# A change to a kernel

A Trainium2 kernel in raw Bass. Each change is traced through the code before it is run; then its result is given, and at the end why.

## The inputs

From the reference program:

~~~python
D_MODEL = 1024
BATCH = 1
SEQ = 512
DEPTH = 1
DEC_BATCH = 1
DEC_SEQ = 32
PAST_LEN = 128
CHUNK = 64
Q_BLOCK = 128
H_A = 8
DH_A = 64
WA = H_A * DH_A
H_B = 8
DK_B = 64
DV_B = 128
QK_B = H_B * DK_B
V_B = H_B * DV_B
CONV_W = 4
CONV_DIM = 2 * QK_B + V_B
N_GROUPS = 4
EXPERTS_PER_GROUP = 8
N_EXPERTS = N_GROUPS * EXPERTS_PER_GROUP
TOP_K = 2
D_EXPERT = 512
MOE_BLOCK = 128
EPS = 1e-6
IN_SPLITS = (WA, WA, WA, H_A, QK_B, QK_B, V_B, H_B, H_B, V_B, D_MODEL, D_MODEL)
D_IN = 3 * WA + H_A + 2 * QK_B + V_B + 2 * H_B + V_B + 2 * D_MODEL
kernel_name = "fox_gdn_hier_moe_streaming_step"
_drawn_inputs = setup_inputs
def setup_inputs(seed: int = 0) -> dict:
    key = jax.random.key(seed)
    ks = jax.random.split(key, 32)
    f32 = jnp.float32
    L = DEPTH
    def nrm(k, shape, scale):
        return jax.random.normal(k, shape, f32) * scale
    def gain(k, shape):
        return 1.0 + 0.05 * jax.random.normal(k, shape, f32)
    dt = jnp.exp(jax.random.uniform(ks[13], (L, H_B), f32, math.log(0.001), math.log(0.1)))
    return {
        "x_prompt": nrm(ks[0], (BATCH, SEQ, D_MODEL), 1.0),
        "x_sample": nrm(ks[1], (DEC_BATCH, DEC_SEQ, D_MODEL), 1.0),
        "cache_fox_k": nrm(ks[2], (L, DEC_BATCH, PAST_LEN, H_A, DH_A), 1.0),
        "cache_fox_v": nrm(ks[3], (L, DEC_BATCH, PAST_LEN, H_A, DH_A), 1.0),
        "cache_fox_logf": jax.nn.log_sigmoid(1.0 + jax.random.normal(ks[4], (L, DEC_BATCH, PAST_LEN, H_A), f32)),
        "state_gdn": nrm(ks[5], (L, DEC_BATCH, H_B, DK_B, DV_B), 0.1),
        "state_gdn_conv": nrm(ks[6], (L, DEC_BATCH, CONV_W - 1, CONV_DIM), 1.0),
        "g_mix": gain(ks[7], (L, D_MODEL)),
        "w_in": nrm(ks[8], (L, D_MODEL, D_IN), D_MODEL ** -0.5),
        "b_f": 1.0 + 0.1 * jax.random.normal(ks[9], (L, H_A), f32),
        "g_qnorm": gain(ks[10], (L, DH_A)),
        "g_knorm": gain(ks[11], (L, DH_A)),
        "w_conv": nrm(ks[12], (L, CONV_W, CONV_DIM), CONV_W ** -0.5),
        "a_log": jnp.log(jax.random.uniform(ks[14], (L, H_B), f32, 1.0, 16.0)),
        "dt_bias": dt + jnp.log(-jnp.expm1(-dt)),
        "g_onorm": gain(ks[15], (L, DV_B)),
        "b_gate": nrm(ks[16], (L, 2 * D_MODEL), 0.1),
        "w_br_a": nrm(ks[17], (L, WA, D_MODEL), WA ** -0.5),
        "w_br_b": nrm(ks[18], (L, V_B, D_MODEL), V_B ** -0.5),
        "w_out": nrm(ks[19], (L, D_MODEL, D_MODEL), D_MODEL ** -0.5),
        "g_ffn": gain(ks[20], (L, D_MODEL)),
        "w_grp": nrm(ks[21], (L, D_MODEL, N_GROUPS), D_MODEL ** -0.5),
        "b_grp": nrm(ks[22], (L, N_GROUPS), 0.01),
        "w_exp": nrm(ks[23], (L, D_MODEL, N_EXPERTS), D_MODEL ** -0.5),
        "b_exp": nrm(ks[24], (L, N_EXPERTS), 0.01),
        "w_e1": nrm(ks[25], (L, N_EXPERTS, D_MODEL, D_EXPERT), D_MODEL ** -0.5),
        "w_e3": nrm(ks[26], (L, N_EXPERTS, D_MODEL, D_EXPERT), D_MODEL ** -0.5),
        "w_e2": nrm(ks[27], (L, N_EXPERTS, D_EXPERT, D_MODEL), D_EXPERT ** -0.5),
    }
def setup_inputs(seed=0):
    import zlib
    import numpy as np
    out = dict(_drawn_inputs(seed))
    spreads = {}
    factors = {'b_grp': 2.777, 'b_exp': 4.275}
    for name, (base, spread) in spreads.items():
        noise = np.random.default_rng([zlib.crc32(name.encode()), seed]).standard_normal(out[name].shape)
        drawn = base * np.exp(spread * noise) if base else spread * noise
        out[name] = __import__('jax').numpy.asarray(drawn.astype(out[name].dtype))
    for name, factor in factors.items():
        out[name] = (out[name] * factor).astype(out[name].dtype)
    return out
~~~

## The kernel

This version passes the check below. Parts that the changes do not touch are left out, as marked.

~~~python
from contextlib import ExitStack
import concourse.bass as bass
from concourse import mybir
DT = mybir.dt
F32, F32R, I32, U32 = DT.float32, DT.float32r, DT.int32, DT.uint32
ALU = mybir.AluOpType
ACT = mybir.ActivationFunctionType
AX = mybir.AxisListType
D = 1024
KD = D // 128
NS, NP = 32, 512
NT = NS + NP
# ... lines 13 to 41 left out
C_GB = C_GA + D
# ... lines 43 to 47 left out
class Marks:
    def __init__(self, sem, names):
        self.sem, self.at, self.made = sem, {n: i + 1 for i, n in enumerate(names)}, 0
    def mark(self, ins, name):
        self.made += 1
        assert self.at[name] == self.made, (name, self.at[name], self.made)
# ... lines 54 to 57 left out
    def __init__(self, eng, sem, start=0):
        self.eng, self.sem, self.n = eng, sem, start
# ... lines 60 to 95 left out
    def sem(self, name, ctx=None):
        s = self.nc.alloc_semaphore(name=name)
        if ctx is None:
            self.stage_sems.append(s)
        return s
# ... lines 101 to 114 left out
def build(nc, ins, outs):
    k = Kernel(nc, ins, outs)
    k.chains = {}
    with k.top:
        for which in ("vector", "scalar"):
# ... lines 120 to 124 left out
        k.table = nc.dram_tensor("token_rows", [NT, D], F32).ap()
        k.ytok = nc.dram_tensor("choice_rows", [4 * NT, D // 2], F32).ap()
# ... lines 127 to 132 left out
        rows = k.top.enter_context(ExitStack())
        with ExitStack() as mixer:
# ... lines 135 to 141 left out
            with ExitStack() as k.stream_ctx:
# ... lines 143 to 173 left out
                k.x = k.sb("x_rows", [128, 5, D], F32, rows)
# ... lines 175 to 178 left out
def start(k):
# ... lines 180 to 197 left out
    x = k.sb("x_in", [128, 5, D], F32, k.stage)
    k.junk = k.sb("nt_sq", [128, D], F32, k.stage)
    stat = k.sb("nt_stat", [128, 3, 5], F32, k.stage)
    xn = k.sb("nt_xn", [128, 2, D], F32, k.stage)
    g_mix = k.sb("g_mix_rows", [128, D], F32, k.stage)
    junk, rt, rr = k.junk, stat[:, 1], stat[:, 2]
# ... lines 204 to 206 left out
    gain, zeroed = k.sem("nt_gain"), k.sem("nt_zeroed")
    rms = k.sem("nt_rms")
    normed = k.sem("nt_normed")
    moved = k.sem("nt_moved")
    hi_done = k.sem("nt_hi")
    lo_done = k.sem("nt_lo")
    with nc.Block() as block:
        @block.vector
        def _(v):
# ... lines 216 to 231 left out
            def normalise(t):
                c0, n = TILES[t]
                v.wait_ge(rms, t + 1)
                c(nc.vector.reciprocal(rr[0:n, t:t + 1], rt[0:n, t:t + 1]))
                if t >= 2:
                    v.wait_ge(moved, t - 1)
                nc.vector.scalar_tensor_tensor(out=xn[0:n, t % 2, :], in0=x[0:n, t, :], scalar=rr[0:n, t:t + 1],
# ... lines 239 to 252 left out
        def _(g):
# ... lines 254 to 258 left out
            g.memset(k.first_stream.raw[:, 0], 0.0).then_inc(zeroed, 1)
# ... lines 260 to 278 left out
        def _(sp):
            for t, (c0, n) in enumerate(TILES):
                src = i["x_sample"][0] if t == 0 else i["x_prompt"][0, 128 * (t - 1):128 * t, :]
                sp.dma_start(x[0:n, t, :], src).then_inc(x_loaded[t], 16)
                if t == 0:
                    sp.dma_start(g_mix[:], i["g_mix"].broadcast_to([128, D])).then_inc(gain, 16)
            sp.wait_ge(zeroed, 1)
# ... lines 286 to 307 left out
        def _(a):
            c = k.chain(a, "scalar")
            a.wait_ge(early, 1)
            def squares(t):
                c0, n = TILES[t]
                a.wait_ge(x_loaded[t], 16)
                c(nc.scalar.activation(junk[0:n, :], x[0:n, t, :], ACT.Square, accum_out=stat[0:n, 0, t:t + 1]))
                nc.scalar.activation(rt[0:n, t:t + 1], stat[0:n, 0, t:t + 1], ACT.Sqrt, bias=k.eps[0:n, :],
                                     scale=1.0 / D).then_inc(rms, 1)
            def high(t):
                c0, n = TILES[t]
                a.wait_ge(moved, t + 1)
                for b in range(2):
                    nc.scalar.activation(k.xhi[:, 4 * b:4 * b + 4, c0:c0 + n],
                                         k.bank[4 + 2 * (t % 2) + b][:, 0:4 * n].rearrange("p (k n) -> p k n", k=4),
                                         ACT.Copy).then_inc(hi_done, 1)
# ... lines 324 to 334 left out
        def _(pe):
            pe.wait_ge(ints, 1)
            for t, (c0, n) in enumerate(TILES):
# ... lines 338 to 340 left out
                for d in range(KD):
                    last = nc.tensor.transpose(k.bank[4 + 2 * (t % 2) + d // 4][:, (d % 4) * n:(d % 4) * n + n],
                                               xn[0:n, t % 2, 128 * d:128 * d + 128], k.ident[0:n, 0:n])
                last.then_inc(moved, 1)
# ... lines 345 to 352 left out
    k.rows = {"x": (k.xhi, k.xlo)}
# ... lines 354 to 357 left out
class Stream:
# ... lines 359 to 374 left out
        before = sum(1 for j in range(c) if self.emptier[j] == self.emptier[c])
# ... lines 376 to 390 left out
    def split_hi(self, a, c):
# ... lines 392 to 395 left out
        self.k.nc.scalar.activation(self.whi[:, c % OPS, 0:nk, :], self.raw[:, c % RAWS, 0:nk, :], ACT.Copy)\
# ... lines 397 to 439 left out
def convolved_projections(k):
# ... lines 441 to 445 left out
    with ExitStack() as ctx:
# ... lines 447 to 455 left out
        logged, rows, turned, copied = (k.sem("sm_" + n) for n in ("logged", "rows", "turned", "copied"))
# ... lines 457 to 468 left out
        with nc.Block() as block:
# ... lines 470 to 492 left out
            def _(pe):
                for d in range(KD):
                    s.part(pe, 0, 1, d)
                for c in range(NCC):
                    s.product(pe, c + 1)
                    if c == 4:
# ... lines 499 to 502 left out
                        last.then_inc(turned, 1)
# ... lines 504 to 508 left out
            def _(a):
# ... lines 510 to 514 left out
                c_(nc.scalar.activation(k.sm_coef[64:72, :], k.sm_coef[64:72, :], ACT.Copy, scale=-1.0))
                c_(nc.scalar.activation(k.gq[:], k.gq[:], ACT.Copy, scale=DH ** -0.5))
                s.split_hi(a, LEAD)
                for c in range(NCC):
# ... lines 519 to 522 left out
                    nc.scalar.activation(cin[:, c % 2, 3:3 + NS], s.bank(c + 1, 0)[:, 0:NS], ACT.Copy)
                    nc.scalar.activation(cin[:, c % 2, 6 + NS:6 + HALF], s.bank(c + 1, 0)[:, NS:HALF], ACT.Copy)\
# ... lines 525 to 527 left out
                    nc.scalar.activation(cin[:, c % 2, 6 + HALF:6 + NT], s.bank(c + 1, 1)[:, 0:HALF], ACT.Copy)\
# ... lines 529 to 539 left out
            def _(v):
# ... lines 541 to 553 left out
                for c in range(NCC):
# ... lines 555 to 559 left out
                    if c == 5:
                        v.wait_ge(turned, 1)
# ... lines 562 to 581 left out
class Norms:
    def __init__(self, k, name, items, sq, rt, pairs):
        self.k, self.items, self.sq, self.rt, self.pairs = k, items, sq, rt, pairs
        self.nsq, self.nrt, self.npairs = sq.shape[1], rt.shape[1], len(pairs)
        self.squared, self.summed, self.logged, self.rooted, self.scaled = (
            k.sem(f"{name}_{n}") for n in ("squared", "summed", "logged", "rooted", "scaled"))
    def square(self, g, j):
        T, c = self.items[j][0:2]
# ... lines 590 to 592 left out
        self.k.nc.gpsimd.tensor_tensor(self.sq[:, j % self.nsq, :], T[:, c, :], T[:, c, :], ALU.mult).then_inc(self.squared, 1)
    def sums(self, pe, group):
        for j in group:
            pe.wait_ge(self.squared, j + 1)
# ... lines 597 to 628 left out
    def scale(self, v, group):
        for j in group:
            T, c, f = self.items[j][0:3]
            v.wait_ge(self.rooted, j + 1)
            self.k.nc.vector.scalar_tensor_tensor(out=T[:, c, :], in0=T[:, c, :], scalar=f, in1=self.rt[:, j % self.nrt, :],
                                                  op0=ALU.mult, op1=ALU.mult).then_inc(self.scaled, 1)
def delta_net(k):
# ... lines 636 to 642 left out
    rows = lambda a: slice(64 * a, 64 * a + 64)
# ... lines 644 to 652 left out
    with ExitStack() as ctx:
# ... lines 654 to 680 left out
        sem = lambda name: k.sem("g_" + name)
# ... lines 682 to 686 left out
        zeroed, unit, blocks_in, solved, flipped, back = (sem(n) for n in ("zeroed", "unit", "blocks_in", "solved", "flipped", "back"))
# ... lines 688 to 708 left out
        before, after = lambda t: S[:, (t + 1) % 2], lambda t: S[:, t % 2]
# ... lines 710 to 716 left out
        with nc.Block() as block:
            @block.sync
            def _(sp):
# ... lines 720 to 746 left out
                for r in range(1, 5):
                    for w, made, rows_out, gone in ((0, mt_m, k.mt_rows, mt_out), (1, at_m, k.at_rows, at_out)):
                        for a in A:
                            made.wait(sp, (r, a))
# ... lines 751 to 766 left out
                sp.wait_ge(zeroed, 2)
# ... lines 768 to 1132 left out
            def _(s):
                act = nc.scalar.activation
                def keep(name):
                    for c, h in fill.halves(name):
# ... lines 1137 to 1141 left out
                        act(dst, s_.bank(c, h)[:, 0:HALF], ACT.Copy if i < 4 else ACT.Silu).then_inc(s_.emptied_of(c), 1)
# ... lines 1143 to 1176 left out
                def keep_values(t, b):
                    w = width(t)
                    vT.wait(s, (t, b))
                    vgot.mark(act(vt[0:w, 512 * b:512 * b + 512], J[0:w, :], ACT.Copy), (t, b))
                def keep_inner(t):
                    w = width(t)
                    wsum.wait(s, t)
                    wgot.mark(act(inner(t)[:, :, 0:w], J[:, 0:4 * w].rearrange("p (u n) -> p u n", u=4), ACT.Copy, scale=-1.0), t)
                def keep_out(t):
                    w = width(t)
                    for a in A:
                        osum.wait(s, (t, a))
                        out.mark(act(k.yb[:, a::2, cols(t)], O[a][:, 0:4 * w].rearrange("p (u n) -> p u n", u=4), ACT.Copy),
# ... lines 1190 to 1216 left out
                for t in chunks:
                    low_m.wait(s, t)
                    lowa_c.mark(act(low[0:64], B[0][0:64, 0:256].rearrange("p (u n) -> p u n", u=8), ACT.Copy), t)
                    lowb_c.mark(act(low[64:128], B[1][64:128, 0:256].rearrange("p (u n) -> p u n", u=8), ACT.Copy), t)
# ... lines 1221 to 1223 left out
                    cross_c.mark(act(cross[64:128], B[4][64:128].rearrange("p (u n) -> p u n", u=8), ACT.Copy), t)
# ... lines 1225 to 1237 left out
            def _(g):
# ... lines 1239 to 1250 left out
                gp.memset(Xs[:], 0.0).then_inc(zeroed, 1)
                gp.memset(Xt[:], 0.0).then_inc(zeroed, 1)
# ... lines 1253 to 1333 left out
def head_rows(k):
# ... lines 1335 to 1352 left out
    with nc.Block() as block:
# ... lines 1354 to 1380 left out
        def _(pe):
# ... lines 1382 to 1384 left out
            def turn(t, bank, src, turned, copied):
# ... lines 1386 to 1390 left out
                last.then_inc(turned, 1)
# ... lines 1392 to 1467 left out
        def _(a):
# ... lines 1469 to 1474 left out
            def keep_values(t):
                n = TILES[t][1]
                a.wait_ge(tv, t + 1)
                nc.scalar.activation(vt[0:n, t, :], bv[t % 2][0:n, :], ACT.Copy).then_inc(vc, 1)
            def high(h):
                a.wait_ge(gate, h + 1)
                nc.scalar.activation(k.ybh[:, h, :], k.yb[:, h, :], ACT.Copy).then_inc(hi, 1)
            c = k.chain(a, "scalar")
            c(nc.scalar.activation(k.bgate[:], k.bgate[:], ACT.Copy, scale=0.5))
# ... lines 1484 to 1506 left out
def fox_heads(k):
# ... lines 1508 to 1524 left out
    masked, bias, biasc, score, biased, probs, scaled, turned, turnedc, out, outh, outl = (
        k.sem("f_" + n) for n in ("masked", "bias", "biasc", "score", "biased", "probs", "scaled", "turned", "turnedc",
                                  "out", "outh", "outl"))
    low_heads = k.sem("f_low_heads")
    S, T, O, Z = k.bank[2:4], k.bank[4:6], k.bank[6], k.bank[7]
    sides = [(a, f) for a in A for f in (slice(0, SK), slice(SK, NK))]
    with nc.Block() as block:
        @block.gpsimd
        def _(g):
            def mask(j):
# ... lines 1535 to 1537 left out
                if 0 < t < 4:
                    g.wait_ge(biased, j)
# ... lines 1540 to 1556 left out
        def _(pe):
# ... lines 1558 to 1568 left out
            def scores(j):
# ... lines 1570 to 1572 left out
                if j >= 1:
                    pe.wait_ge(biased, j)
# ... lines 1575 to 1579 left out
            def turn(j):
# ... lines 1581 to 1585 left out
                for a in A:
                    for i, (m0, mn) in enumerate(blocks):
                        last = nc.tensor.transpose(T[a][0:mn, i * n:i * n + n], pr[0:n, j % 2, a, m0:m0 + mn], k.ident[0:n, 0:n])
                last.then_inc(turned, 1)
# ... lines 1590 to 1616 left out
        def _(v):
# ... lines 1618 to 1628 left out
            def biases(j):
# ... lines 1630 to 1633 left out
                if j >= 2:
                    v.wait_ge(turned, j - 1)
# ... lines 1636 to 1641 left out
                nc.vector.tensor_scalar(st[0:n, 1, 2 * j:2 * j + 2], st[0:n, 0, 2 * j:2 * j + 2], -1.0, None, ALU.mult)\
                    .then_inc(biased, 1)
# ... lines 1644 to 1668 left out
        def _(a):
# ... lines 1670 to 1677 left out
            def spread(p, i):
                x, f = sides[i]
                a.wait_ge(bias, 4 * p + i + 1)
                if p >= 2 and i == 0:
                    a.wait_ge(biased, 5 * (p - 1))
                nc.scalar.activation(ncb[:, p % 2, x, f], Z[:, 0:f.stop - f.start], ACT.Copy).then_inc(biasc, 1)
            def exps(j):
                p, t = items[j]
                n, nk, blocks = sizes(t)
                a.wait_ge(biased, j + 1)
# ... lines 1688 to 1692 left out
            def copy(j):
                p, t = items[j]
                n, nk, blocks = sizes(t)
                a.wait_ge(turned, j + 1)
                if j >= 1:
                    a.wait_ge(out, j)
                for x in A:
                    if t == 0:
                        nc.scalar.activation(pT[:, x, 0:n], T[x][:, 0:n], ACT.Copy)
                        last = nc.scalar.activation(pT[0:NS, x, n:2 * n], T[x][0:NS, n:2 * n], ACT.Copy)
                    else:
                        last = nc.scalar.activation(pT[:, x, 0:nk], T[x][:, 0:nk], ACT.Copy)
                last.then_inc(turnedc, 1)
            def high(j):
# ... lines 1707 to 1709 left out
                nc.scalar.activation(k.yah[:, p, c0:c0 + n], O[:, 0:n], ACT.Copy).then_inc(outh, 1)
# ... lines 1711 to 1723 left out
def mixed_rows(k):
# ... lines 1725 to 1730 left out
    with nc.Block() as block:
# ... lines 1732 to 1758 left out
        def _(a):
            for c in range(KD):
# ... lines 1761 to 1771 left out
                nc.scalar.activation(mp[:, :, 0, c, :], prompt(c), ACT.Copy, scale=0.5)
                nc.scalar.activation(ms[:, 0, c, :], tmp[:, c % 2, 0:NS], ACT.Copy, scale=0.5).then_inc(high, 1)
# ... lines 1774 to 1795 left out
class OutStream:
# ... lines 1797 to 1812 left out
    def split_hi(self, a, j):
# ... lines 1814 to 1816 left out
        self.k.nc.scalar.activation(self.whi[:, j % KD, :], self.raw[:, j % KD, :], ACT.Copy).then_inc(self.hi, 1)
# ... lines 1818 to 1839 left out
ROW0 = [NP] + [128 * t for t in range(4)]
NL = 8 + NE
def expert_tensors(k):
    nc, ctx = k.nc, k.experts
    sem = lambda name: k.sem(name, ctx)
    k.w1, k.w3, k.w2 = [], [], []
    k.w1_loaded, k.w3_loaded, k.w2_loaded = ([sem(f"{w}_loaded{s}") for s in range(n)]
                                             for w, n in (("w1", RING + 1), ("w3", RING + 1), ("w2", RING)))
    for s in range(2):
        k.w1.append(k.sb(f"e_w1_{s}", [128, KD, FE], F32, k.rings))
        k.w3.append(k.sb(f"e_w3_{s}", [128, KD, FE], F32, k.rings))
        k.w2.append(k.sb(f"e_w2_{s}", [128, FE // 128, D], F32, k.rings))
    s, size = 2, 4 * KD * FE
    k.w1.append(k.over(f"e_w1_{s}", [128, KD, FE], F32, "late", 0))
    k.w3.append(k.over(f"e_w3_{s}", [128, KD, FE], F32, "late", size))
    k.w2.append(k.over(f"e_w2_{s}", [128, FE // 128, D], F32, "late", 2 * size))
    k.w1.append(k.over("e_w1_3", [128, KD, FE], F32, "late", 3 * size))
    k.w3.append(k.sb("e_w3_3", [128, KD, FE], F32, k.rings, high=True))
    k.halves = k.table.rearrange("t (two n) -> (t two) n", two=2)
    k.rest, k.begun, k.front = [sem(f"rest{i}") for i in range(3)], sem("b_begun"), [sem(f"front{i}") for i in range(2)]
    k.router_loaded, k.turned, k.copied = (sem(n) for n in ("router_loaded", "b_turned", "b_copied"))
    k.idx = k.sb("slot_token", [128, NB], I32, ctx)
    k.dst = k.sb("slot_target", [128, NB], I32, ctx)
    k.eid = k.sb("more_expert", [1, MORE], I32, ctx)
    k.nmore = k.sb("more_blocks", [1, 1], I32, ctx)
    k.wt = k.sb("token_weight", [128, 5, 2], F32, ctx)
    keep = lambda name, *dims: k.sb("c_" + name, [128] + list(dims), F32, ctx)
    k.lg, k.gm, k.em8, k.rank = keep("logits", 5, NL), keep("gmax", 5, 8), keep("emax", 5, 8), keep("rank", 2, 5)
    k.oh, k.iota, k.token, k.total = keep("oh", 2, 5, NE), keep("iota", NE), keep("token", 5), keep("total", NE)
    k.slots, k.half = keep("slots", 2 * SLOTS), keep("half", 2)
    k.last_tabled, k.cleared = sem("last_tabled"), sem("b_cleared")
    k.gain = k.sb("g_ffn_runs", [128, KD], F32, ctx)
    k.xn, k.xg = keep("xn", D), k.sb("b_rows", [128, RING, D // 2], F32, ctx)
    k.first_oh = k.over("c_first_oh", [128, 5, SLOTS], F32, "b_rows")
    k.sb("b_work", [128, D], F32, ctx)
    k.xT = k.over("b_xT", [128, KD, SLOTS], F32, "b_work")
    k.hm = k.over("b_hidden", [128, FE // 2], F32, "b_work", 4 * KD * SLOTS)
    k.hT = k.over("b_hiddenT", [128, 2, 128], F32, "b_work", 4 * KD * SLOTS + 2 * FE)
    k.xn_s = [k.over("c_xn_sample0", [128, D // 2], F32, "late", 16 * KD * FE),
              k.over("c_xn_sample1", [128, D // 2], F32, "b_work", 4 * KD * SLOTS)]
    k.joined = sem("b_joined")
    k.early = lambda name, *dims, dt=F32: k.within("c_" + name, [128] + list(dims), dt, "e_w3_3", size)
    k.wr, k.br, k.gcol = k.early("w_router", KD, NL), k.early("b_router", NL), k.early("g_ffn_cols", KD)
def load_router(k, sp):
    with k.nc.allow_non_contiguous_dma(reason="router columns"):
        for dst, src in ((k.wr[:, :, 0:GROUPS], k.i["w_grp"][0].rearrange("(k p) n -> p k n", p=128)),
                         (k.wr[:, :, 8:], k.i["w_exp"][0].rearrange("(k p) n -> p k n", p=128)),
                         (k.gcol[:], k.i["g_ffn"][0].rearrange("(k p) -> p k", p=128)),
                         (k.br[:, 0:GROUPS], k.i["b_grp"].broadcast_to([128, GROUPS])),
                         (k.br[:, 8:], k.i["b_exp"].broadcast_to([128, NE])),
                         (k.gain[:], k.i["g_ffn"][0].rearrange("(p k) -> p k", k=KD))):
            sp.dma_start(dst, src).then_inc(k.router_loaded, 16)
def expert_matrix(k, name, e):
    src = k.i[name]
    return src[0, e] if isinstance(e, int) else src[0, bass.ds(e, 1)].rearrange("o r n -> (o r) n")
def load_weights(k, sp, name, tiles, loaded, e, slot):
    src = expert_matrix(k, name, e).rearrange("(p k) n -> p (k n)", p=128)
    sp.dma_start(tiles[slot][:].rearrange("p k n -> p (k n)"), src).then_inc(loaded[slot], 16)
def load_up(k, sp, e, slot):
    load_weights(k, sp, "w_e1", k.w1, k.w1_loaded, e, slot)
    load_weights(k, sp, "w_e3", k.w3, k.w3_loaded, e, slot)
def load_half(k, sp, name, tile, part, e, loaded):
    src = expert_matrix(k, name, e).rearrange("(p k) n -> p (k n)", p=128)
    half = slice(2048 * part, 2048 * part + 2048)
    sp.dma_start(tile[:].rearrange("p k n -> p (k n)")[:, half], src[:, half]).then_inc(loaded, 16)
def load_down_half(k, sp, e, slot, part, loaded):
    src = expert_matrix(k, "w_e2", e).rearrange("(a p b) n -> p a (b n)", a=2, p=128)
    sp.dma_start(k.w2[slot][:].rearrange("p (a b) n -> p a (b n)", a=2)[:, part], src[:, part]).then_inc(loaded, 16)
def load_down(k, sp, e, slot):
    src = expert_matrix(k, "w_e2", e).rearrange("(a p b) n -> p a (b n)", a=2, p=128)
    sp.dma_start(k.w2[slot][:].rearrange("p (a b) n -> p a (b n)", a=2), src).then_inc(k.w2_loaded[slot], 16)
# ... lines 1911 to 1929 stand in the diff
    def on_sync(sp):
        for j in (2 * KD - 2, 2 * KD - 1):
            o.load(sp, j)
        sp.wait_ge(padded, 2)
        load_router(k, sp)
        for e in range(2):
            load_up(k, sp, e, e)
            load_down(k, sp, e, e)
        sp.wait_ge(projected, 2)
        load_weights(k, sp, "w_e1", k.w1, k.w1_loaded, 2, 2)
        sp.wait_ge(projected, 4)
        load_weights(k, sp, "w_e3", k.w3, k.w3_loaded, 2, 2)
        sp.wait_ge(projected, 5)
        load_down(k, sp, 2, 2)
# ... lines 1944 to 1949 stand in the diff
        g.memset(k.br[:], NEG).then_inc(padded, 1)
        g.iota(iN[:], pattern=[[1, NE]], base=0, channel_multiplier=0).then_inc(made, 1)
        g.iota(sN[:].rearrange("p (a g r) -> p a g r", a=2, r=SPREAD), pattern=[[0, 2], [1, SLOTS // SPREAD], [SLOTS // SPREAD, SPREAD]],
               base=0, channel_multiplier=0).then_inc(made, 1)
        g.iota(token_i[:], pattern=[[256, 5]], base=-256 - 2 * NT, channel_multiplier=2).then_inc(made, 1)
        g.wait_ge(made, 3)
        g.iota(token_i[:, 0:1], pattern=[[0, 1]], base=2 * NP - 2 * NT, channel_multiplier=2).then_inc(made, 1)
        for j in (2 * KD - 2, 2 * KD - 1):
            o.split_lo(g, j)
# ... lines 1959 to 1969 stand in the diff
            a.wait_ge(turned, m + 1)
            if m >= 3:
                a.wait_ge(scored, m - 2)
            nc.scalar.activation(xT[m % 3][:, :, 0:n], bank[:, 0:4 * n].rearrange("p (k n) -> p k n", k=4), ACT.Copy)\
                .then_inc(moved, 1)
        c = k.chain(a, "scalar")
        for j in (2 * KD - 2, 2 * KD - 1):
            o.split_hi(a, j)
        a.wait_ge(zeroed, 1)
        for i, t, c0, n in tiles:
            a.wait_ge(added0, i + 1)
            nc.scalar.activation(junk[0:n, :], k.x[0:n, t, 0:512], ACT.Square, accum_out=s0[0:n, t:t + 1]).then_inc(squared, 1)
            a.wait_ge(squared, i + 1)
        move(0, tiles[0][3], 0, TA)
        for s in range(1, RING):
            nc.scalar.activation(k.xg[:, s, :], k.striu[:, 0:1].broadcast_to([128, D // 2]), ACT.Copy).then_inc(k.cleared, 1)
        a.wait_ge(based, 1)
        for i, t, c0, n in tiles:
            if i >= 1:
                move(i, n, 0, TA)
            a.wait_ge(added1, i + 1)
            c(nc.scalar.activation(junk[0:n, :], k.x[0:n, t, 512:], ACT.Square, accum_out=s1[0:n, t:t + 1]))
            nc.scalar.activation(rt[0:n, t:t + 1], s1[0:n, t:t + 1], ACT.Sqrt, bias=s0[0:n, t:t + 1],
# ... lines 1993 to 2003 stand in the diff
                    last = nc.scalar.activation(xn_s[h][0:n, :].rearrange("n (k p) -> n p k", k=4), rows[:, :, 4 * h:4 * h + 4],
                                                ACT.Copy, scale=rr[0:n, t:t + 1])
                last.then_inc(k.normed, 1)
    def on_tensor(pe):
        def turn(i, t, n, h, bank):
            if h == 0:
                pe.wait_ge(added0, 5 if i == 0 else i + 1)
            else:
                pe.wait_ge(added1, i + 1)
            if i >= 1:
                pe.wait_ge(moved, 2 * i + h - 1)
            for d in range(4):
                last = nc.tensor.transpose(bank[:, d * n:d * n + n], k.x[0:n, t, 512 * h + 128 * d:512 * h + 128 * d + 128],
                                           k.ident[0:n, 0:n])
            last.then_inc(turned, 1)
        def score(i, n, h):
            pe.wait_ge(moved, 2 * i + h + 1)
            if h == 0:
                pe.wait_ge(weighed, 1)
                if i >= 2:
                    pe.wait_ge(biased, i - 1)
            for d in range(4):
                last = nc.tensor.matmul(L[i % 2][0:n, 0:NL], xT[(2 * i + h) % 3][:, d, 0:n], k.wr[:, 4 * h + d, :],
                                        start=(h == 0 and d == 0), stop=(h == 1 and d == 3))
            last.then_inc(scored, 1)
        def count(i, n):
            pe.wait_ge(chosen, i + 1)
            if i >= 1:
                pe.wait_ge(ranked, i)
                nc.tensor.matmul(C[0:n, 0:NE], k.ones[:, 0:n], run[:, i % 2, :], start=True, stop=False)
            nc.tensor.matmul(C[0:n, 0:NE], k.striu[0:n, 0:n], both[0:n, slot(i), :], start=(i == 0), stop=True).then_inc(counted, 1)
        def place(i, n):
            pe.wait_ge(ranked, i + 1)
            for j in range(2):
                at = 2 * NE * (i == 4) + NE * j
                last = nc.tensor.matmul(S[:, at:at + NE], r1[j][0:n, :], b1[0:n, j, :],
                                        start=(i in (0, 4) and j == 0), stop=(i >= 3 and j == 1))
            last.then_inc(listed, 1)
        def first_rows(i):
            t, n = tiles[i][1], tiles[i][3]
            pe.wait_ge(columns, i + 1)
            for h in range(2):
                last = nc.tensor.matmul(TA[64 * h:64 * h + 64, :], k.first_oh[0:n, t, :], k.x[0:n, t, 512 * h:512 * h + 512],
                                        start=(i == 0), stop=(i == 4))
            if i == 4:
                last.then_inc(placed, 1)
        def project(i, chunks):
            if i >= 2:
                pe.wait_ge(added1, i - 1)
            return o.second_half(pe, P[i % 2], tiles[i][1], i == 0, chunks)
        project(0, range(KD)).then_inc(projected, 1)
        for i, t, c0, n in tiles:
            turn(i, t, n, 0, TA)
            if i < 4:
                project(i + 1, range(KD // 2))
            if i >= 1:
                count(i - 1, tiles[i - 1][3])
            score(i, n, 0)
            turn(i, t, n, 1, TB)
            if i == 0:
                project(1, range(KD // 2, KD)).then_inc(projected, 1)
            if 1 <= i < 4:
                place(i - 1, tiles[i - 1][3])
            score(i, n, 1)
            if 1 <= i < 4:
                project(i + 1, range(KD // 2, KD)).then_inc(projected, 1)
        place(3, tiles[3][3])
        first_rows(0)
        first_rows(1)
        count(4, tiles[4][3])
        pe.wait_ge(chosen, 6)
# ... lines 2075 to 2078 left out
    def on_vector(v):
        c = k.chain(v, "vector")
        V.memset(s0[:], 0.0).then_inc(zeroed, 1)
# ... lines 2082 to 2092 left out
        for i, t, c0, n in tiles:
            V.tensor_tensor(k.x[0:n, t, 0:512], k.x[0:n, t, 0:512], k.bank[2 + t][0:n, :], ALU.add).then_inc(added0, 1)
        v.wait_ge(made, 4)
# ... lines 2096 to 2099 left out
        V.tensor_tensor(k.wr[:], k.wr[:], k.gcol[:].unsqueeze(2).broadcast_to([128, KD, NL]), ALU.mult).then_inc(weighed, 1)
        v.wait_ge(squared, 5)
        V.tensor_scalar(s0[:], s0[:], 1.0 / D, EPS, ALU.mult, ALU.add).then_inc(based, 1)
# ... lines 2103 to 2121 left out
        for i, t, c0, n in tiles:
            rows = slice(0, n)
            v.wait_ge(projected, i + 1)
            V.tensor_tensor(k.x[rows, t, 512:], k.x[rows, t, 512:], P[i % 2][rows, :], ALU.add).then_inc(added1, 1)
            if i >= 1:
                ranks(i - 1)
            v.wait_ge(rms, i + 1)
            V.reciprocal(rr[rows, t:t + 1], rt[rows, t:t + 1]).then_inc(inverted, 1)
            v.wait_ge(inverted, i + 1)
            v.wait_ge(scored, 2 * i + 2)
            V.scalar_tensor_tensor(out=k.lg[rows, t, :], in0=L[i % 2][rows, 0:NL], scalar=rr[rows, t:t + 1],
                                   in1=k.br[rows, :], op0=ALU.mult, op1=ALU.add).then_inc(biased, 1)
            v.wait_ge(biased, i + 1)
# ... lines 2135 to 2147 left out
            V.tensor_tensor(both[rows, slot(i), :], k.oh[rows, 0, t, :], k.oh[rows, 1, t, :], ALU.add).then_inc(chosen, 1)
            v.wait_ge(chosen, i + 1)
# ... lines 2150 to 2152 left out
            else:
                op.then_inc(chosen, 1)
# ... lines 2155 to 2160 left out
        v.wait_ge(placed, 1)
# ... lines 2162 to 2168 left out
def expert_blocks(k):
# ... lines 2170 to 2175 left out
    to = k.sb("b_target", [128, 1], I32, ctx)
    spare = k.sb("b_spare", [SLOTS, 4], F32, ctx)
    xg = k.xg
    xT, hm, hT = k.xT, k.hm, k.hT
    y = k.over("b_y", [128, D // 2], F32, "late", 16 * KD * FE)
    T = lambda name, *dims: k.sb("m_" + name, [128] + list(dims), F32, ctx)
    which, second, target = T("sums", 2 * NE), T("second", NE), T("target", NE)
    gd, e2, gs, wa = T("gdiff", 5, GROUPS), T("e2", 5), T("gsum", 5), T("wa", 5)
    full, ov, oi, ob = T("full", further - 1), T("over", NE), T("cum", 2, NE), T("before", NE)
    obr, q, s_ = T("obr", 10), T("q", 10), T("s", 10)
# ... lines 2186 to 2189 left out
    blk, more, tv = T("blk", 10), T("more", 10), T("tokens", 2, 5)
# ... lines 2191 to 2194 left out
    nothing = k.over("b_nothing", [128, D // 2], F32, "c_xn", 2 * D)
    ohw = T("last_weight", 2, 5)
    other = k.over("m_other", [128, 2 * SLOTS], F32, "c_xn", past)
    b1 = k.over("m_blk_oh", [128, 10, MORE], F32, "c_xn", past)
    cmpj, ejf = k.over("m_cmpj", [128, MORE, NE], F32, "c_xn"), T("ejf", MORE)
    names = ("index", "first", "up", "silu", "hidden", "hturned", "hcopied", "down", "out")
    turned, copied = k.turned, k.copied
# ... lines 2202 to 2204 left out
    blank, blanked, weighed, last_made, last_turned, last_kept, last_in, finished = (k.sem("m_" + n) for n in (
        "blank", "blanked", "weighed", "last_made", "last_turned", "last_kept", "last_in", "finished"))
# ... lines 2207 to 2210 left out
    S, M, X = k.bank[7], k.bank[6], (k.bank[0], k.bank[5])
# ... lines 2212 to 2214 left out
    def fetch(g, b, half, n, prev):
        wait(g, turned, prev + 1)
# ... lines 2217 to 2248 left out
    def products(pe, b, u, nu, d2, nd, half, m, own=False, ahead=None, halves=False):
        if own:
            turn(pe, b, half, m).then_inc(turned, 1)
        pe.wait_ge(copied, 2 * b + 1)
        wait(pe, hidden, b)
        for bank, w, loaded, made in ((1, k.w1, k.w1_loaded, first), (2, k.w3, k.w3_loaded, up)):
# ... lines 2255 to 2257 left out
            for d in range(KD):
# ... lines 2259 to 2262 left out
                for a in range(2):
                    last = nc.tensor.matmul(k.bank[bank][sl[a], 0:FH], xT[:, d, :], w[u][:, d, FH * a:FH * a + FH],
# ... lines 2265 to 2267 left out
            last.then_inc(made, 1)
        if ahead is not None:
            turn(pe, b + 1, *ahead).then_inc(turned, 1)
# ... lines 2271 to 2284 left out
    def scalar_part(a, b, u, nu, d2, nd, half, m, own=False, ahead=None, halves=False):
# ... lines 2286 to 2290 left out
        nc.scalar.activation(y[:], k.bank[4][:], ACT.Copy).then_inc(out, 1)
    def columns(v, b, a):
        if a == 0:
            v.wait_ge(turned, b + 1)
            wait(v, up, b)
        f = slice(4 * a, 4 * a + 4)
        nc.vector.tensor_tensor(xT[:, f], X[a][:, 0:4 * SLOTS].rearrange("p (k s) -> p k s", k=4),
# ... lines 2298 to 2345 left out
    yrows = k.over("y_rows", [128, 5, 2, D], F32, "late", 6 * KD * FE)
    whole = k.ytok.rearrange("(m two) n -> m (two n)", two=2)
    def load_rows(eng):
        eng.wait_ge(all_in, 1)
        for m, t in enumerate(ORDER):
            for j in range(2):
                c0, rows = NT * j + ROW0[t], TILES[t][1]
# ... lines 2353 to 2434 left out
    def on_tensor(pe):
# ... lines 2436 to 2451 left out
        turn_first().then_inc(turned, 1)
# ... lines 2453 to 2455 left out
        pe.wait_ge(weighed, 1)
# ... lines 2457 to 2475 left out
    def on_scalar(a):
# ... lines 2477 to 2480 left out
        def beside(b):
            if b == NE - 2:
                a.wait_ge(last_turned, 1)
                nc.scalar.activation(last_rows[:, 1:5, :], k.bank[6][:].rearrange("p (t n) -> p t n", t=4), ACT.Copy)
                nc.scalar.activation(last_rows[:, 0, 0:NS], k.bank[7][:, 0:NS], ACT.Copy).then_inc(last_kept, 1)
                for t in ORDER[2:]:
                    n = TILES[t][1]
                    last = nc.scalar.activation(weigh[0:n, t, 0:n], k.ident[0:n, 0:n], ACT.Copy, scale=k.wt[0:n, t, 1:2])
                last.then_inc(weighed, 1)
        run_blocks(a, scalar_part, beside)
    def on_vector(v):
# ... lines 2492 to 2503 left out
                c(V.tensor_tensor(gs[:], gs[:], wa[:], ALU.mult))
                c(V.reciprocal(k.wt[:, :, 0], gs[:]))
                c(V.tensor_tensor(k.wt[:, :, 1], k.wt[:, :, 0], e2[:], ALU.mult))
                c(V.tensor_scalar(full[:], k.iota[:, 1:further], float(SLOTS), None, ALU.mult))
                c(V.tensor_tensor(cmpt[:], k.total[:].unsqueeze(2).broadcast_to([128, NE, further - 1]),
                                  full[:].unsqueeze(1).broadcast_to([128, NE, further - 1]), ALU.is_gt))
                c(V.tensor_reduce(ov[:], cmpt[:], AX.X, ALU.add))
            if b == 1:
                c(V.tensor_copy(oi[:, 0], ov[:]))
                cur, step = 0, 1
                while step < NE:
                    c(V.tensor_copy(oi[:, 1 - cur, 0:step], oi[:, cur, 0:step]))
                    c(V.tensor_tensor(oi[:, 1 - cur, step:], oi[:, cur, step:], oi[:, cur, 0:NE - step], ALU.add))
                    cur, step = 1 - cur, 2 * step
                assert cur == 1
                c(V.tensor_tensor(ob[:], oi[:, 1], ov[:], ALU.subtract))
            if b == 2:
                c(V.tensor_tensor(tmp[:], k.oh[:].rearrange("p j t e -> p (j t) e"),
                                  ob[:].unsqueeze(1).broadcast_to([128, 10, NE]), ALU.mult))
                c(V.tensor_reduce(obr[:], tmp[:], AX.X, ALU.add))
                c(V.tensor_tensor(cmpq[:], pairs(k.rank[:]).unsqueeze(2).broadcast_to([128, 10, further - 1]),
                                  full[:].unsqueeze(1).broadcast_to([128, 10, further - 1]), ALU.is_ge))
                c(V.tensor_reduce(q[:], cmpq[:], AX.X, ALU.add))
                c(V.scalar_tensor_tensor(out=s_[:], in0=q[:], scalar=-float(SLOTS), in1=pairs(k.rank[:]),
                                         op0=ALU.mult, op1=ALU.add))
                c(V.scalar_tensor_tensor(out=blk[:], in0=q[:], scalar=-1.0, in1=obr[:], op0=ALU.add, op1=ALU.add))
                c(V.tensor_scalar(more[:], q[:], 0.5, None, ALU.is_gt))
                c(V.tensor_tensor(tv[:], more[:].rearrange("p (j t) -> p j t", j=2),
                                  k.token[:].unsqueeze(1).broadcast_to([128, 2, 5]), ALU.mult))
            def ranked(j):
                return V.tensor_tensor(r1[:], k.slots[:].unsqueeze(1).broadcast_to([128, 5, 2 * SLOTS]),
                                       s_[:, 5 * j:5 * j + 5].unsqueeze(2).broadcast_to([128, 5, 2 * SLOTS]), ALU.is_equal)
            if b == 3:
                c(V.tensor_tensor(b1[:], k.iota[:, 0:MORE].unsqueeze(1).broadcast_to([128, 10, MORE]),
                                  blk[:].unsqueeze(2).broadcast_to([128, 10, MORE]), ALU.is_equal))
                c(V.tensor_tensor(b1[:], b1[:], pairs(tv[:]).unsqueeze(2).broadcast_to([128, 10, MORE]), ALU.mult))
                ranked(0).then_inc(coded, 1)
            if b == 5:
                v.wait_ge(listed, 1)
                ranked(1).then_inc(coded, 1)
            if b == 6:
                v.wait_ge(listed, 2)
                c(V.tensor_tensor(cmpj[:], oi[:, 1].unsqueeze(1).broadcast_to([128, MORE, NE]),
                                  k.iota[:, 0:MORE].unsqueeze(2).broadcast_to([128, MORE, NE]), ALU.is_le))
                c(V.tensor_reduce(ejf[:], cmpj[:], AX.X, ALU.add))
                c(V.tensor_copy(k.eid[:], ejf[0:1, :]))
                V.memset(nothing[:], 0.0).then_inc(blank, 1)
                c(V.tensor_copy(which[:, 0:2 * MORE], M[:, 0:2 * MORE]))
                V.scalar_tensor_tensor(out=k.idx[:, NE:], in0=which[:, 0:MORE], scalar=k.half[:, 0:1],
                                       in1=which[:, MORE:2 * MORE], op0=ALU.add, op1=ALU.add)
                c(aim(which, MORE, k.dst[:, NE:]))
                V.tensor_copy(k.nmore[:], oi[0:1, 1, NE - 1:NE]).then_inc(planned, 1)
            if b in (NE - 4, NE - 3):
                if b == NE - 4:
                    v.wait_ge(blanked, 16)
                    c(V.tensor_tensor(ohw[:], k.oh[:, :, :, NE - 1], k.wt[:].rearrange("p t j -> p j t"), ALU.mult))
                for t in range(3) if b == NE - 4 else range(3, 5):
                    V.tensor_scalar(last_oh[:, t, :], k.slots[:], k.rank[:, 0, t:t + 1], ohw[:, 0, t:t + 1],
                                    ALU.is_equal, ALU.mult)
                    c(V.tensor_scalar(other[:], k.slots[:], k.rank[:, 1, t:t + 1], ohw[:, 1, t:t + 1],
                                      ALU.is_equal, ALU.mult))
                    last = V.tensor_tensor(last_oh[:, t, :], last_oh[:, t, :], other[:], ALU.add)
                    if t < 4:
                        c(last)
                    else:
                        last.then_inc(last_made, 1)
        columns(v, 0, 0)
        columns(v, 0, 1)
        V.tensor_tensor(gd[:], k.lg[:, :, 0:GROUPS], k.gm[:, :, 0:1].broadcast_to([128, 5, GROUPS]), ALU.subtract)
        V.tensor_tensor(e2[:], k.em8[:, :, 1], k.em8[:, :, 0], ALU.subtract).then_inc(diffs, 1)
# ... lines 2574 to 2580 stand in the diff
            rows = TILES[t][1]
            v.wait_ge(k.got[2 * m + j], 16)
            if before:
                v.wait_ge(added, before)
            V.scalar_tensor_tensor(out=k.x[0:rows, t, :], in0=yrows[0:rows, t, j, :], scalar=k.wt[0:rows, t, j:j + 1],
                                   in1=k.x[0:rows, t, :], op0=ALU.mult, op1=ALU.add).then_inc(added, 1)
        def finish(m):
            t = ORDER[m]
            rows = TILES[t][1]
            v.wait_ge(last_in, m + 1)
            v.wait_ge(added, 2 * m + 2 if m < 2 else m + 3)
            for a in range(2):
                f = slice(512 * a, 512 * a + 512)
                V.tensor_tensor(k.x[0:rows, t, f], k.x[0:rows, t, f], END[m][a][0:rows, :], ALU.add).then_inc(finished, 1)
        for m in range(2):
            add_choice(m, 0, 0)
            add_choice(m, 1, 2 * m + 1)
        add_choice(2, 0, 0)
        finish(0)
        finish(1)
        add_choice(3, 0, 0)
        finish(2)
        add_choice(4, 0, 0)
        finish(3)
        finish(4)
    return on_sync, on_gpsimd, on_scalar, on_tensor, on_vector
def choices_and_experts(k):
    choices, experts = project_and_choose(k), expert_blocks(k)
    with k.nc.Block() as block:
        @block.sync
        def _(sp):
            choices[0](sp)
            experts[0](sp)
        @block.gpsimd
        def _(g):
            choices[1](g)
            experts[1](g)
        @block.scalar
        def _(a):
            choices[2](a)
            experts[2](a)
        @block.tensor
        def _(pe):
            choices[3](pe)
            experts[3](pe)
        @block.vector
        def _(v):
            choices[4](v)
            experts[4](v)
_INS = ["x_prompt", "x_sample", "cache_fox_k", "cache_fox_v", "cache_fox_logf", "state_gdn", "state_gdn_conv", "g_mix",
        "w_in", "b_f", "g_qnorm", "g_knorm", "w_conv", "a_log", "dt_bias", "g_onorm", "b_gate", "w_br_a", "w_br_b",
        "w_out", "g_ffn", "w_grp", "b_grp", "w_exp", "b_exp", "w_e1", "w_e3", "w_e2"]
_OUTS = {"y_p": (1, NP, D), "y_s": (1, NS, D)}
for _s, _n in (("p", NP), ("s", NS)):
    _OUTS.update({"k_" + _s: (1, 1, _n, H, DH), "v_" + _s: (1, 1, _n, H, DH), "logf_" + _s: (1, 1, _n, H),
                  "state_" + _s: (1, 1, H, DH, DV), "conv_" + _s: (1, 1, CONV_W - 1, CONV_CH)})
def kernel(**inputs):
    import numpy as _np
    import concourse.bacc as _bacc
    from concourse.bass_utils import run_bass_kernel_spmd as _run
    nc = _bacc.Bacc("TRN2", target_bir_lowering=False, num_devices=1, dynamic_dma_scratch_size=4096)
    arrays, ins, outs = {}, {}, {}
    for name in _INS:
        a = _np.ascontiguousarray(inputs[name])
        arrays["in_" + name] = a
        ins[name] = nc.dram_tensor("in_" + name, a.shape, F32, kind="ExternalInput").ap()
    for name, shape in _OUTS.items():
        outs[name] = nc.dram_tensor("out_" + name, shape, F32, kind="ExternalOutput").ap()
    build(nc, ins, outs)
    r = _run(nc, [arrays], core_ids=[0])
    return tuple(r.results[0]["out_" + name] for name in _OUTS)
~~~

## The check

Each version is built for the chip and then run in the instruction-level simulator with its race detector on. The run must end, and the outputs must be finite and agree with the reference within bounds. A version can fail by a data race, a semaphore race, a deadlock, NaN or inf, wrong values, a read of memory that it has not written, or a refusal by the build. The simulator fills memory that was never written with NaN and refuses most reads of bytes that still belong to an earlier tile.

## Change 1, to the kernel above

~~~diff
--- before.py
+++ after.py
@@ -1911,19 +1911,20 @@
 def project_and_choose(k):
     nc, o = k.nc, k.out_stream
     V, T = nc.vector, k.early
-    xn, xn_s, junk, xT = k.xn, k.xn_s, k.xn_s[1], [T(f"xT{m}", 4, 128) for m in range(3)]
+    xn, xn_s, junk, xT = [k.xn, T("xn_odd", D)], k.xn_s, k.xn_s[1], [T(f"xT{m}", 4, 128) for m in range(3)]
     s0, s1, rt, rr = T("sum0", 5), T("sum1", 5), T("root", 5), T("rms", 5)
     iN, sN, token_i = T("iota_i", NE, dt=I32), T("slot_i", 2 * SLOTS, dt=I32), T("token_i", 5, dt=I32)
     gi, gf, pen, em, ei, ef = T("gidx", 8, dt=U32), T("gsel", 1), T("penalty", GROUPS), T("em", NE), T("eidx", 8, dt=U32), T("esel", 2)
     both, run, tmp = T("both", 3, NE), T("run", 2, NE), T("tmp", NE)
     r1, b1 = [T(f"rank_oh{j}", 2 * SLOTS) for j in range(2)], T("blk_oh", 2, NE)
-    made, padded, zeroed, based, weighed, added0, added1, squared, rms, tabled, turned, moved, scored, biased, chosen, \
+    made, padded, zeroed, based, weighed, added0, added1, squared, rms, turned, moved, scored, biased, chosen, \
         counted, ranked, listed, projected, columns, inverted, k.picked, k.normed = (k.sem("c_" + n) for n in (
-            "made", "padded", "zeroed", "based", "weighed", "added0", "added1", "squared", "rms", "tabled", "turned", "moved",
+            "made", "padded", "zeroed", "based", "weighed", "added0", "added1", "squared", "rms", "turned", "moved",
             "scored", "biased", "chosen", "counted", "ranked", "listed", "projected", "columns", "inverted", "picked", "normed"))
     sums = both[:, 0:2, :].rearrange("p a e -> p (a e)")
     other, scaled = T("first_other", SLOTS), T("first_scaled", 1)
-    k.tabled, placed = tabled, k.sem("c_placed")
+    k.tabled = tabled = [k.sem(f"c_tabled{j}") for j in range(2)]
+    placed = k.sem("c_placed")
     P, TA, TB, L, C, S = k.bank[0:2], k.bank[2], k.bank[3], k.bank[4:6], k.bank[6], k.bank[7]
     slot = lambda i: i % 2 if i < 4 else 2
     tiles = [(i, t, TILES[t][0], TILES[t][1]) for i, t in enumerate(ORDER)]
@@ -1944,6 +1945,7 @@
         load_weights(k, sp, "w_e1", k.w1, k.w1_loaded, 3, 3)
         sp.wait_ge(k.normed, 5)
         sp.wait_ge(k.picked, 1)
+        sp.wait_ge(tabled[1], 32)
         load_weights(k, sp, "w_e3", k.w3, k.w3_loaded, 3, 3)
     def on_gpsimd(g):
         g.memset(k.wr[:], 0.0).then_inc(padded, 1)
@@ -1959,11 +1961,12 @@
         for i, t, c0, n in tiles:
             g.wait_ge(k.normed, i + 1)
             if i < 4:
-                g.dma_start(k.table[ROW0[t]:ROW0[t] + n, :], xn[0:n, :]).then_inc(tabled, 16)
+                g.dma_start(k.table[ROW0[t]:ROW0[t] + n, :], xn[i % 2][0:n, :]).then_inc(tabled[i % 2], 16)
             else:
                 for h in range(2):
                     g.dma_start(k.table[ROW0[t]:ROW0[t] + n, 512 * h:512 * h + 512], xn_s[h][0:n, :]).then_inc(k.last_tabled, 16)
-        g.wait_ge(tabled, 64)
+        for j in range(2):
+            g.wait_ge(tabled[j], 32)
     def on_scalar(a):
         def move(i, n, h, bank):
             m = 2 * i + h
@@ -1993,11 +1996,11 @@
                                  scale=1.0 / D).then_inc(rms, 1)
             move(i, n, 1, TB)
             a.wait_ge(inverted, i + 1)
-            if 1 <= i < 4:
-                a.wait_ge(tabled, 16 * i)
+            if 2 <= i < 4:
+                a.wait_ge(tabled[i % 2], 16)
             rows = k.x[0:n, t, :].rearrange("n (p k) -> n p k", k=KD)
             if i < 4:
-                nc.scalar.activation(xn[0:n, :].rearrange("n (k p) -> n p k", k=KD), rows, ACT.Copy,
+                nc.scalar.activation(xn[i % 2][0:n, :].rearrange("n (k p) -> n p k", k=KD), rows, ACT.Copy,
                                      scale=rr[0:n, t:t + 1]).then_inc(k.normed, 1)
             else:
                 for h in range(2):
@@ -2574,7 +2577,8 @@
         c(V.tensor_copy(which[:], S[:, 0:2 * NE]))
         c(V.tensor_tensor(which[:], which[:], S[:, 2 * NE:4 * NE], ALU.add))
         aim(which, NE, k.dst[:, 0:NE]).then_inc(targets, 1)
-        v.wait_ge(k.tabled, 64)
+        for j in range(2):
+            v.wait_ge(k.tabled[j], 32)
         run_blocks(v, vector_part, beside)
         def add_choice(m, j, before):
             t = ORDER[m]
~~~

### Trace

1. The hunks in order.
   - `xn` becomes a list: `k.xn` and a new `T("xn_odd", D)` placed through `k.early`, inside `e_w3_3`.
   - The name `tabled` leaves the unpacked semaphore tuple. A list of two semaphores, `c_tabled0` and `c_tabled1`, takes its place in `tabled` and `k.tabled`.
   - The sync queue gains `sp.wait_ge(tabled[1], 32)` before the `w_e3` load into slot 3.
   - The gpsimd stores read `xn[i % 2]` and increment `tabled[i % 2]`. The closing wait of 64 becomes two waits of 32.
   - The scalar wait `tabled >= 16 * i` for i = 1..3 becomes `tabled[i % 2] >= 16` for i = 2, 3, and the write goes to `xn[i % 2]`.
   - The vector wait of 64 before `run_blocks` becomes two waits of 32.

2. Unpacking. The left side now has made, padded, zeroed, based, weighed, added0, added1, squared, rms, turned, moved (11), then scored, biased, chosen, counted, ranked, listed, projected, columns, inverted, k.picked, k.normed (11). The string tuple holds 11 on its first line and 11 more, in the same order. 22 names meet 22 semaphores, and no name shifts.

3. Space: does another 4096-byte row fit the early region? `k.early` places tiles in `e_w3_3`, of `size = 4 * KD * FE` = 4·8·512 = 16384 bytes per partition. With NL = 40, NE = 32, SLOTS = 64 (the 64-row halves of `TA` agree), the bytes are as follows.
   - `w_router` 1280, `b_router` 160, `g_ffn_cols` 32: 1472.
   - Three `xT` of 2048: 6144, running 7616.
   - `s0, s1, rt, rr` at 20 each: 80, running 7696.
   - `iN` 128, `sN` 512, `token_i` 20: running 8356.
   - `gi` 32, `gf` 4, `pen` 16, `em` 128, `ei` 32, `ef` 8: running 8576.
   - `both` 384, `run` 256, `tmp` 128: running 9344.
   - `r1` two of 512, `b1` 256: running 10624.
   - `other` 256, `scaled` 4: running 10884.
   - `xn_odd` 4096: 14980.
   
   Rounding each small tile to 32 bytes adds about 156, giving 15136. That leaves more than 1200 bytes below 16384, so the region holds it.

4. Semaphore budget. One semaphore goes and two come, so the net is +1 against the 256 on the core, of which some are reserved. The full total cannot be formed from the printed lines. The names `c_tabled0` and `c_tabled1` are distinct from every printed name.

5. Who owns the bytes of `xn_odd`, and who takes them next? The tile's home is `e_w3_3`, itself an allocation in `k.rings`. The printed load that overwrites it is `load_weights(k, sp, "w_e3", k.w3, k.w3_loaded, 3, 3)`. Slots 0 and 1 are separate tensors and slot 2 is an overlay of "late". Before the change, the stores to `k.table` read only `k.xn` and `xn_s`, outside this region, so that load needed only `k.normed >= 5` and `k.picked >= 1`. Now stores 1 and 3 read bytes inside it, and `normed` says that the scalar engine finished writing, not that store 3's DMA finished reading. Does a line cover that read? The new `sp.wait_ge(tabled[1], 32)` stands directly before the load. Stores with odd i below 4 are i = 1 and i = 3, 16 each, total 32. The DMA page of the Trainium skill says that only the full count means that all data landed, and 32 is that full count. The overwrite is ordered after both reads.

6. The load just above, `w_e1` slot 3, goes to the "late" area at 3 * size. It does not meet `xn_odd`, so it needs no such wait.

7. Scalar writes by hand.
   - i = 0: no wait, writes `xn[0]`, `normed` to 1. Gpsimd waits 1, stores it, `tabled[0]` toward 16.
   - i = 1: no wait, writes `xn[1]`. The old wait of 16 protected `k.xn` from store 0, but the target is now another buffer, whose first write this is. No store reads it yet.
   - i = 2: `tabled[0] >= 16`, which only store 0 can have met, since store 2 is issued after `normed >= 3`. Writing `xn[0]` is safe.
   - i = 3: `tabled[1] >= 16`, which only store 1 can have met, since store 3 needs `normed >= 4`. Writing `xn[1]` is safe.
   - i = 4: writes `xn_s`, with `last_tabled`; unchanged.

8. Could two stores in flight share one semaphore and meet a wait by mixed increments? Stores 0 and 1 may now be in flight together, and stores 2 and 3 as well, but each pair is on different semaphores. Within `tabled[0]`, store 2 is issued after `normed = 3`, which follows the scalar wait for store 0's full 16. The same chain holds for `tabled[1]` with stores 1 and 3. The increments of each semaphore are therefore ordered, and the values 16 and 32 are unambiguous. A single shared semaphore with overlapped stores and a wait for 16 at i = 2 would have failed here; the split closes it.

9. Shapes and initialisation. `ORDER` must put the sample tile last, since `i == 4` is handled with `xn_s` and row offset NP; `TILES` and `ORDER` themselves are left out. The scalar writes `xn[i % 2][0:n, :]` over all 1024 columns through the `(k p) -> p k` view, and the store reads `[0:n, :]`. `xn_odd` is `[128, D]` F32, like `k.xn`. Each read is covered by the same trip's write. Scalar writing SBUF and a gpsimd-issued DMA reading it are legal.

10. Readers of the table. Gpsimd continues into the experts' part only after both waits of 32, so all four stores of prompt rows are complete, 64 in all. The sample rows stay with `last_tabled`, untouched. The gathers keep their ordering.

11. Overlays of `c_xn`. `b_nothing`, `m_other`, `m_blk_oh` and `m_cmpj` name `"c_xn"`, which is still the tile made by `keep("xn", D)`. The vector queue writes them in `beside` after waiting for `tabled[0]` and `tabled[1]` at 32. The reads of `k.xn` by stores 0 and 2 are complete by then. The new tile is called `c_xn_odd`, so the lookup name stays with the old one.

12. Deadlock: does the sync wait close a cycle? `tabled[1] = 32` needs store 3, which needs `normed >= 4`. The sync queue already waited for `normed >= 5` just above. Store 3 sits on the gpsimd queue before the wait for `normed` 5, and needs nothing from slot 3's load. The scalar wait at i = 3 needs store 1, issued after `normed` 2. No cycle forms.

13. Remaining uses. The printed uses of `k.tabled` are the vector waits, now indexed. Expert lines 2353 to 2434 are left out, so any use there cannot be checked.

14. Weighing. No printed line yields a fault. Next is the buffer's reuse at i = 3, closed by `a.wait_ge(tabled[i % 2], 16)`. The forecast is a pass, with small doubt over unseen uses and the semaphore total.

Verdict before the run: it passes the check (chance of passing: 90 in 100).

### Result

The version passed the check.

## Why change 1 passed

A near version failed with a semaphore race:

~~~text
SemaphoreRace: Activation (I-9059) waits for semaphore $172 c_tabled >= 16, which can be met by Pool (I-8683) (incremented it to 16) and also by Pool (I-8685) (incremented it to 32): on hardware the wait may pass after either.
~~~

From that version to this one (the hunks that bear on the fault; 2 others are left out):

~~~diff
--- before.py
+++ after.py
@@ -1918,11 +1918,12 @@
     both, run, tmp = T("both", 3, NE), T("run", 2, NE), T("tmp", NE)
     r1, b1 = [T(f"rank_oh{j}", 2 * SLOTS) for j in range(2)], T("blk_oh", 2, NE)
-    made, padded, zeroed, based, weighed, added0, added1, squared, rms, tabled, turned, moved, scored, biased, chosen, \
+    made, padded, zeroed, based, weighed, added0, added1, squared, rms, turned, moved, scored, biased, chosen, \
         counted, ranked, listed, projected, columns, inverted, k.picked, k.normed = (k.sem("c_" + n) for n in (
-            "made", "padded", "zeroed", "based", "weighed", "added0", "added1", "squared", "rms", "tabled", "turned", "moved",
+            "made", "padded", "zeroed", "based", "weighed", "added0", "added1", "squared", "rms", "turned", "moved",
             "scored", "biased", "chosen", "counted", "ranked", "listed", "projected", "columns", "inverted", "picked", "normed"))
     sums = both[:, 0:2, :].rearrange("p a e -> p (a e)")
     other, scaled = T("first_other", SLOTS), T("first_scaled", 1)
-    k.tabled, placed = tabled, k.sem("c_placed")
+    k.tabled = tabled = [k.sem(f"c_tabled{j}") for j in range(2)]
+    placed = k.sem("c_placed")
     P, TA, TB, L, C, S = k.bank[0:2], k.bank[2], k.bank[3], k.bank[4:6], k.bank[6], k.bank[7]
     slot = lambda i: i % 2 if i < 4 else 2
@@ -1961,9 +1962,10 @@
             g.wait_ge(k.normed, i + 1)
             if i < 4:
-                g.dma_start(k.table[ROW0[t]:ROW0[t] + n, :], xn[i % 2][0:n, :]).then_inc(tabled, 16)
+                g.dma_start(k.table[ROW0[t]:ROW0[t] + n, :], xn[i % 2][0:n, :]).then_inc(tabled[i % 2], 16)
             else:
                 for h in range(2):
                     g.dma_start(k.table[ROW0[t]:ROW0[t] + n, 512 * h:512 * h + 512], xn_s[h][0:n, :]).then_inc(k.last_tabled, 16)
-        g.wait_ge(tabled, 64)
+        for j in range(2):
+            g.wait_ge(tabled[j], 32)
     def on_scalar(a):
         def move(i, n, h, bank):
@@ -1996,5 +1998,5 @@
             a.wait_ge(inverted, i + 1)
             if 2 <= i < 4:
-                a.wait_ge(tabled, 16 * (i - 1))
+                a.wait_ge(tabled[i % 2], 16)
             rows = k.x[0:n, t, :].rearrange("n (p k) -> n p k", k=KD)
             if i < 4:
~~~

The weak point is the scalar engine's rewrite of `xn[0]` at i = 2. Stores 0 and 1 may now be in flight together, because the old wait `a.wait_ge(tabled, 16 * i)` at i = 1 is gone. The passing kernel before the change made every rewrite of `k.xn` wait for all earlier stores, so only one store counted by `tabled` was ever in flight.

The near version kept one semaphore and waited `16 * (i - 1)`, which is 16 at i = 2. Its message says that `c_tabled >= 16` can be met by Pool I-8683 and also by I-8685, likely stores 0 and 1. The DMA page of the Trainium skill gives the same rule: two DMAs in flight on one semaphore can fill each other's count, so each in-flight slot needs its own.

Here `then_inc(tabled[i % 2], 16)` and `a.wait_ge(tabled[i % 2], 16)` split the counts. Store 2 is issued only after `normed` is 3, which follows the full 16 of store 0. Store 3 follows store 1 in the same way. So 16 and 32 have one meaning on each semaphore.

The second risk is `xn_odd`, which lies inside `e_w3_3`. The slot 3 `w_e3` load overwrites it, and `sp.wait_ge(tabled[1], 32)` holds that load until stores 1 and 3 have finished.

The trace in hindsight. The forecast was right. Step 8 decided it, with the hand run in step 7: it asked whether two stores in flight could meet one wait, and named the shared semaphore that the near version's run then showed failing. Step 5 closed the overlay of `xn_odd` by the added sync wait. The recount of step 3 gives 14980 bytes, and 15136 after rounding to 32, against 16384. It takes `FE` = 512 and `SLOTS` = 64 from values not printed as constants, and the 32-byte rounding is a guess. Steps 4, 9 and 13 left the semaphore total, `ORDER` and unseen uses of `k.tabled` open. The pass settles them for the build and the simulator; the chip was not run.

To carry over. When a single buffer becomes two and their DMAs can be in flight together, check that each buffer has its own completion semaphore, or that each increment which a wait does not count is ordered after that wait or after the increments that it counts. Check too that any later load over the new buffer's bytes is ordered after the stores that read it, as a wait for their full count orders it here.
